# A change to a kernel

A Trainium2 kernel in raw Bass for eight cores. Each change is traced through the code before it is run; then its result is given, and at the end why.

## The inputs

From the reference program:

~~~python
D_MODEL = 1024
BATCH = 8
SEQ = 4096
DEPTH = 1
HEAD_DIM = 64
CONV_WIDTH = D_MODEL // 2
CONV_K = 3
LRU_WIDTH = D_MODEL
LRU_HEADS = LRU_WIDTH // HEAD_DIM
LRU_CONV_K = 4
LRU_C = 8.0
MIX_WIDTH = CONV_WIDTH + LRU_WIDTH
IN_COLS = 3 * CONV_WIDTH + 2 * LRU_WIDTH
D_FF = 4 * D_MODEL
EPS = 1e-6
def setup_inputs(seed: int = 0) -> dict:
    key = jax.random.key(seed)
    ks = jax.random.split(key, 20)
    L = DEPTH
    nrm = jax.random.normal
    x = nrm(ks[0], (BATCH, SEQ, D_MODEL), jnp.float32)
    norm_mix_g = 1.0 + 0.02 * nrm(ks[1], (L, D_MODEL), jnp.float32)
    w_in = nrm(ks[2], (L, D_MODEL, IN_COLS), jnp.float32) * D_MODEL ** -0.5
    conv_w = nrm(ks[3], (L, CONV_K, CONV_WIDTH), jnp.float32) * CONV_K ** -0.5
    rnn_conv_w = nrm(ks[4], (L, LRU_CONV_K, LRU_WIDTH), jnp.float32) * LRU_CONV_K ** -0.5
    rnn_conv_b = 0.01 * nrm(ks[5], (L, LRU_WIDTH), jnp.float32)
    w_a = nrm(ks[6], (L, LRU_HEADS, HEAD_DIM, HEAD_DIM), jnp.float32) * HEAD_DIM ** -0.5
    b_a = 0.01 * nrm(ks[7], (L, LRU_WIDTH), jnp.float32)
    w_x = nrm(ks[8], (L, LRU_HEADS, HEAD_DIM, HEAD_DIM), jnp.float32) * HEAD_DIM ** -0.5
    b_x = 0.01 * nrm(ks[9], (L, LRU_WIDTH), jnp.float32)
    a_c = jax.random.uniform(ks[10], (L, LRU_WIDTH), jnp.float32, 0.9, 0.999)
    s = a_c ** (1.0 / LRU_C)
    lru_lambda = jnp.log(s) - jnp.log1p(-s)
    g_norm_conv = 1.0 + 0.02 * nrm(ks[11], (L, CONV_WIDTH), jnp.float32)
    g_norm_rnn = 1.0 + 0.02 * nrm(ks[12], (L, LRU_WIDTH), jnp.float32)
    w_out = nrm(ks[13], (L, MIX_WIDTH, D_MODEL), jnp.float32) * MIX_WIDTH ** -0.5
    norm_mlp_g = 1.0 + 0.02 * nrm(ks[14], (L, D_MODEL), jnp.float32)
    w_mlp_in = nrm(ks[15], (L, D_MODEL, D_FF), jnp.float32) * D_MODEL ** -0.5
    w_mlp_out = nrm(ks[16], (L, D_FF, D_MODEL), jnp.float32) * D_FF ** -0.5
    final_norm_g = 1.0 + 0.02 * nrm(ks[17], (D_MODEL,), jnp.float32)
    return {"x": x, "norm_mix_g": norm_mix_g, "w_in": w_in, "conv_w": conv_w,
            "rnn_conv_w": rnn_conv_w, "rnn_conv_b": rnn_conv_b,
            "w_a": w_a, "b_a": b_a, "w_x": w_x, "b_x": b_x,
            "lru_lambda": lru_lambda, "g_norm_conv": g_norm_conv,
            "g_norm_rnn": g_norm_rnn, "w_out": w_out, "norm_mlp_g": norm_mlp_g,
            "w_mlp_in": w_mlp_in, "w_mlp_out": w_mlp_out,
            "final_norm_g": final_norm_g}
~~~

## The kernel

This version passes the check below. Parts that the changes do not touch are left out, as marked.

~~~python
import contextlib
import numpy as np
import concourse.bass as bass
import concourse.mybir as mybir
from concourse.bass_utils import run_bass_kernel_spmd
F32 = mybir.dt.float32
BF16 = mybir.dt.bfloat16
AF = mybir.ActivationFunctionType
ALU = mybir.AluOpType
AX = mybir.AxisListType
SEQ = 4096
D = 1024
T = 512
NC = SEQ // T
# ... lines 15 to 17 left out
NXH, NACC, NTI, NSQ, NRT = 2, 3, 2, 2, 2
CONV12 = [(kind, i) for i in range(3) for kind in ("gc", "v", "gb")]
CONV12[8:] = [("gc", 3), ("gb", 2), ("v", 3), ("gb", 3)]
# ... lines 21 to 28 stand in the diff
PV_BA = 52
PV_BX = 60
PV_LAM = 68
PV_GC = 76
PV_GR = 80
PV_GMIX = 88
PV_GMLP = 96
PV_GFIN = 104
NPV = 112
# ... lines 38 to 44 stand in the diff
    for t in range(7):
        n = {1: 3, 4: 4}.get(t, 2)
        out += [("xr", t)] + n * W + [CONV12[t]] + (5 - n) * W
    out += [("xr", 7)] + W + [CONV12[7]] + W + [CONV12[8]] + W + CONV12[9:11] + 2 * W + CONV12[11:] + 8 * W
    for j in range(8):
        out += [("wo", j)] + W * (j < 4)
    out += 4 * W
# ... lines 52 to 57 stand in the diff
            if c > 0:
                units.append(("W", n))
            n += 1
        elif c < NC and (u[0] != "gel" or c + 1 < NC):
            units.append(u)
    return units
def program_order():
    ev = []
    def put(when, kind, c, i):
        ev.append((when, len(ev), kind, c, i))
    def gelu_unit(end, c, i):
        put(end - COST["gel"], "gel", c, i)
        put(end + 0.2, "gelu", c, i)
        if i % 4 == 3:
            put(end + 0.1, "ldM", c, i // 4)
    for m in range(4):
        put(-1.0, "ldX", 0, m)
    for k in range(8):
# ... lines 76 to 108 stand in the diff
                    put(end + 0.05, "relu", s, i)
                    put(end + 0.05, "z", s, i)
                else:
                    put(end + 0.05, "add", s, i)
# ... lines 113 to 115 left out
                if i % 16 in MLP_NEXT:
                    put(end + 0.1, "ldW", s, i)
                    for k in MLP_NEXT[i % 16]:
                        n = 4 * (i // 16) + k
                        if s == 0 and n < 16:
# ... lines 121 to 126 stand in the diff
                put(end + 1.2, "his", c, i)
                put(end + 1.1, "taps", c, i)
                put(end + 3.6, "xrb", c, i)
                put(end + 5.6, "bd", c, i)
                u = end + 8.1
                put(u + 0.05, "exp1", c, i)
                put(u + 0.05, "ln1", c, i)
                put(u + 1.8, "exp2", c, i)
                put(u + 3.4, "ln2", c, i)
                put(u + 4.1, "st1", c, i)
                put(u + 5.6, "exp3", c, i)
                put(u + 5.4, "st2", c, i)
                put(u + 9.6, "hst", c, i)
                put(u + 8.5, "y", c, i)
                put(u + 10.3, "sqR", c, i)
                put(u + 12.8, "ssR", c, i)
                if i == 7:
                    put(u + 12.7, "rsR", c, 0)
                    for j in range(8):
                        put(u + 15.1 + 0.8 * j, "ysR", c, j)
                    if c + 1 < NC:
                        for k in range(8):
                            put(end + 9.3 + 1.7 * k, "sqA", c + 1, k)
                            put(end + 11.5 + 1.7 * k, "ssA", c + 1, k)
                        put(end + 26.0, "rsA", c + 1, 0)
            elif kind == "gc":
# ... lines 153 to 158 left out
            elif kind == "gb":
# ... lines 160 to 166 left out
            elif kind == "wo":
                put(end - COST["wo"], "wo", c, i)
# ... lines 169 to 171 left out
                if c + 1 < NC:
# ... lines 173 to 178 left out
        base += length
        if s >= 0:
            put(base + 4.0, "rsF", s, 0)
            for k in range(8):
                put(base + 5.6 + 0.9 * k, "fin", s, k)
                if k % 2:
                    put(base + 6.6 + 0.9 * k, "store", s, k // 2)
# ... lines 186 to 192 stand in the diff
    return [(kind, c, i) for _, _, kind, c, i in ev]
PLAN = program_order()
SQUARES = {"sqA": "ssA", "sqB": "ssB", "sqF": "ssF", "sqR": "ssR"}
SQ_NO = {(SQUARES[kind], c, i): n for n, (kind, c, i) in enumerate(p for p in PLAN if p[0] in SQUARES)}
assert list(SQ_NO) == [p for p in PLAN if p[0] in SQUARES.values()]
def build():
    nc = bass.Bass("TRN2", target_bir_lowering=False)
    x_d = nc.dram_tensor("x", [NC, 128, 8, T], F32, kind="ExternalInput").ap()
    wf_d = nc.dram_tensor("wf", [NBLK, 128, 4096], F32, kind="ExternalInput").ap()
    bd_d = nc.dram_tensor("bd", [128, 2048], F32, kind="ExternalInput").ap()
    pv_d = nc.dram_tensor("pv", [128, NPV], F32, kind="ExternalInput").ap()
    y_d = nc.dram_tensor("y", [NC, 128, 8, T], F32, kind="ExternalOutput").ap()
    ws_d = nc.dram_tensor("ws", [NBLK, 128, 4096], BF16, kind="Internal").ap()
    with contextlib.ExitStack() as es:
        def sb(name, shape, dt):
            return es.enter_context(nc.sbuf_tensor("s_" + name, shape, dt))
        def sem(name):
            return es.enter_context(nc.semaphore(name))
        mring = [sb(f"mring{i}", [128, 4096], BF16) for i in range(NMIX)]
        fring = [sb(f"fring{i}", [128, 4096], BF16) for i in range(NMLP)]
        X = [sb(f"x{b}", [128, 8, T], F32) for b in range(3)]
        zb = sb("z", [128, 8, T], BF16)
        hTa = sb("hTa", [128, 8, T], BF16)
        hTb = sb("hTb", [128, 8, T], BF16)
        ybf = sb("ybf", [128, 12, T], BF16)
        gl = sb("gl", [128, 8, T], F32)
        yc = sb("yc", [128, 4, T], F32)
        xh_t = [sb(f"xh{i}", [128, 516], F32) for i in range(NXH)]
        acc_t = [sb(f"acc{i}", [128, T], F32) for i in range(NACC)]
        ti_t = [sb(f"ti{i}", [128, T], F32) for i in range(NTI)]
        tr_t = [sb(f"tr{i}", [128, T], F32) for i in range(NTI)]
        a_t = [sb(f"a{i}", [128, T], F32) for i in range(NTI)]
        cvh = sb("cvh", [128, 516], F32)
        xrb = [sb(f"xrb{i}", [128, T], BF16) for i in range(2)]
        sq = [sb(f"sq{i}", [128, T], BF16) for i in range(NSQ)]
        rt = [sb(f"rt{i}", [128, T], F32) for i in range(NRT)]
        rsR = sb("rsR", [128, T], F32)
        rsA = rsF = sb("rsAF", [128, T], F32)
        rsB = rsC = sb("rsBC", [128, T], F32)
        bda = sb("bda", [128, 8, 128], BF16)
        bdx = sb("bdx", [128, 8, 128], BF16)
        pv = sb("pv", [128, NPV], F32)
# ... lines 235 to 241 left out
        hstate = sb("hstate", [128, 8], F32)
        mean1024 = sb("mean1024", [128, 128], BF16)
        banks = [es.enter_context(nc.psum_tensor(f"bank{i}", [128, 512], F32)) for i in range(8)]
        bdst = gl[:, 0:4, :].rearrange("p a (b c) -> p (a b) c", c=128)
        d_pv, d_bd = sem("d_pv"), sem("d_bd")
        d_cast = [sem(f"d_cast{i}") for i in range(NBLK)]
        d_m1 = [sem(f"d_m1{i}") for i in range(10)]
        d_mr = [sem(f"d_mr{i}") for i in range(NMIX)]
        d_f1 = [sem(f"d_f1{i}") for i in range(NMLP)]
        d_fr = [sem(f"d_fr{i}") for i in range(NMLP)]
        d_x = [[sem(f"d_x{b}_{m}") for m in range(4)] for b in range(3)]
        d_y = [[sem(f"d_y{b}_{m}") for m in range(4)] for b in range(3)]
        g_set, v_set, a_set = sem("g_set"), sem("v_set"), sem("a_set")
        p_win, p_bd, p_ss, p_ssC, p_wo, p_W = sem("p_win"), sem("p_bd"), sem("p_ss"), sem("p_ssC"), sem("p_wo"), sem("p_W")
        a_sq, a_csq = sem("a_sq"), sem("a_csq")
        a_rsA, a_rsB, a_rsF, a_rsR, a_rsC = (sem("a_rs" + n) for n in "ABFRC")
        a_gel, a_xh, a_tap, a_xrb, a_lru = sem("a_gel"), sem("a_xh"), sem("a_tap"), sem("a_xrb"), sem("a_lru")
# ... lines 259 to 267 stand in the diff
            if n < 7:
                return fring[n - 3], d_m1[n], 16
            slot = (n - 7) % NMIX
            if n < 10:
                return mring[slot], d_m1[n], 16
            return mring[slot], d_mr[slot], 16 * ((n - 10) // NMIX + 1)
        def mlp_in(n):
            slot = n % NMLP
# ... lines 276 to 283 stand in the diff
                def load_mix(n):
                    if n < 10 * NC:
                        blk = n % 10
# ... lines 287 to 289 left out
                def load_mlp(n):
                    if n < 16 * NC:
# ... lines 292 to 304 left out
                    e.dma_start(out=ws_d[10 + n], in_=fring[slot][:]).then_inc(d_cast[10 + n], 16)
                e.dma_start(out=pv[:], in_=pv_d).then_inc(d_pv, 16)
                for kind, c, i in PLAN:
# ... lines 308 to 313 stand in the diff
                    elif kind == "ldM" and c > 0:
                        e.wait_ge(p_win, 28 * c + 4 * i + 4)
                        load_mix(10 * c + i + NMIX)
                    elif kind == "keepM":
# ... lines 318 to 330 left out
                    elif kind == "keepW":
                        keep_mlp(i)
                    elif kind == "store":
                        e.wait_ge(v_fin, 8 * c + 2 * i + 2)
                        e.dma_start(out=y_d[c][:, 2 * i:2 * i + 2, :], in_=X[c % 3][:, 2 * i:2 * i + 2, :]).then_inc(d_y[c % 3][i], 16)
                for b in range(3):
                    for m in range(4):
# ... lines 338 to 349 stand in the diff
                        e.wait_ge(v_cv, 4 * c + i + 1)
                    else:
                        e.wait_ge(v_cy, 4 * c + i + 1)
# ... lines 353 to 357 left out
                for kind, c, i in PLAN:
                    if kind == "ssA":
                        if i == 0 and c > 0:
                            e.wait_ge(a_lru, 9 * (8 * c - 1) + 2)
                        add_square(banks[3], kind, c, i)
                    elif kind == "ssB":
                        if i == 0:
                            e.wait_ge(a_rsR, 2 * c + 1)
                        add_square(banks[4], kind, c, i)
                    elif kind == "ssR":
                        if i == 0 and c > 0:
                            e.wait_ge(a_rsB, 2 * c - 1)
                        add_square(banks[4], kind, c, i)
                    elif kind == "ssF":
                        if i == 0:
                            e.wait_ge(a_rsC, 2 * min(c + 1, NC - 1) + 1)
                        add_square(banks[2], kind, c, i)
                    elif kind == "ssC":
                        e.wait_ge(a_lru, 9 * (8 * c + 7) + 1)
                        for k in range(4):
# ... lines 378 to 397 stand in the diff
                        e.wait_ge(a_xrb, J + 1)
                        if i > 0:
                            e.wait_ge(a_lru, 9 * J - 7)
                        else:
                            e.wait_ge(a_rsA, 2 * c + 1)
                            if c == 0:
                                e.wait_ge(v_set, 6)
# ... lines 405 to 408 left out
                        e.matmul(banks[2][:], lhsT=bda[:, i, :], rhs=xrb[i % 2][:], start=True, stop=True)
                        e.matmul(banks[3][:], lhsT=bdx[:, i, :], rhs=xrb[i % 2][:], start=True, stop=True).then_inc(p_bd, 1)
                    elif kind == "wo":
                        if i == 0:
                            for k in range(3):
# ... lines 414 to 420 stand in the diff
                            if i == 0 and k == 0:
                                e.wait_ge(v_ysC, 4 * c + 4)
                            elif i == 0 and k >= 4:
                                e.wait_ge(v_ysR, 8 * c + k - 3)
                            wv = mix_in(10 * c + 7 + k // 4)[0][:].rearrange("p (k c) -> p k c", k=4)
                            mm = e.matmul(banks[i % 2][:], lhsT=wv[:, k % 4, i * 128:(i + 1) * 128], rhs=ybf[:, k, :], start=(k == 0), stop=(k == 11))
                        mm.then_inc(p_wo, 1)
# ... lines 428 to 439 stand in the diff
                            if g % 4 == 0:
                                e.wait_ge(loaded, count)
                            if i == 0:
                                e.wait_ge(v_hnB, 8 * c + 8)
                            wv = fring[slot][:].rearrange("p (k c) -> p k c", k=8)
                            f0 = g % 4 * 128
                            for k in range(8):
                                mm = e.matmul(bank[:], lhsT=wv[:, k, f0:f0 + 128], rhs=hTb[:, k, :], start=(k == 0), stop=(k == 7))
                        else:
                            j = g - 8
                            if g == 8:
                                for k in (2, 3):
                                    slot, loaded, count = mlp_in(16 * c + 4 * q + k)
# ... lines 453 to 459 stand in the diff
                        mm.then_inc(p_W, 1)
            @block.scalar
            def _(e):
                def act(out, in_, func, **kw):
                    return e.activation(out=out, in_=in_, func=func, **kw)
                def square(kind, c, i, src):
                    n = SQ_NO[SQUARES[kind], c, i]
                    if n >= NSQ:
                        e.wait_ge(p_ss, n + 1 - NSQ)
                    act(sq[n % NSQ][:], src, AF.Square).then_inc(a_sq, 1)
                def rsqrt(rs, bank, done, c, scale=1.0):
                    act(rs[:], bank[:], AF.Ln, bias=EPS, scale=scale).then_inc(done, 1)
                    e.wait_ge(done, 2 * c + 1)
                    act(rs[:], rs[:], AF.Exp, scale=-0.5).then_inc(done, 1)
                e.wait_ge(d_pv, 16)
                act(tmp8[:], pv[:, PV_LAM:PV_LAM + 8], AF.Exp, scale=-1.0).then_inc(a_set, 1)
                e.wait_ge(a_set, 1)
                act(tmp8[:], tmp8[:], AF.Ln, bias=1.0).then_inc(a_set, 1)
                for kind, c, i in PLAN:
                    if kind == "sqA":
                        e.wait_ge(d_x[c % 3][i // 2], 16 * (c // 3 + 1))
                        square(kind, c, i, X[c % 3][:, i, :])
                    elif kind == "sqB":
                        e.wait_ge(v_wo, 8 * c + i + 1)
                        square(kind, c, i, X[c % 3][:, i, :])
                    elif kind == "sqF":
                        e.wait_ge(v_add, 32 * c + 24 + i + 1)
# ... lines 487 to 493 stand in the diff
                            e.wait_ge(p_wo, 8 * c)
                        act(ybf[:, i, :], yc[:, i, :], AF.Square).then_inc(a_csq, 1)
                    elif kind == "rsA":
                        e.wait_ge(p_ss, SQ_NO["ssA", c, 7] + 1)
                        if c >= 3:
                            e.wait_ge(v_fin, 8 * (c - 2))
                        elif c > 0:
                            e.wait_ge(v_hnA, 8 * c)
                        rsqrt(rsA, banks[3], a_rsA, c)
                    elif kind == "rsB":
                        e.wait_ge(p_ss, SQ_NO["ssB", c, 7] + 1)
                        e.wait_ge(v_ysC, 4 * c + 4)
                        rsqrt(rsB, banks[4], a_rsB, c)
                    elif kind == "rsF":
                        e.wait_ge(p_ss, SQ_NO["ssF", c, 7] + 1)
                        e.wait_ge(v_hnA, 8 * min(c + 3, NC))
                        if c > 0:
                            e.wait_ge(v_fin, 8 * c)
                        rsqrt(rsF, banks[2], a_rsF, c)
                    elif kind == "rsR":
                        e.wait_ge(p_ss, SQ_NO["ssR", c, 7] + 1)
                        if c > 0:
                            e.wait_ge(v_ysR, 8 * c)
                        rsqrt(rsR, banks[4], a_rsR, c)
                    elif kind == "rsC":
                        e.wait_ge(p_ssC, 4 * c + 4)
                        if c > 0:
# ... lines 521 to 551 stand in the diff
                        if J >= NTI:
                            e.wait_ge(v_st, 3 * (J - NTI) + 3)
                        act(tr_t[i % NTI][:], banks[2][:], AF.Exp, bias=nba[:, i:i + 1], scale=-1.0).then_inc(a_lru, 1)
                        act(ti_t[i % NTI][:], banks[3][:], AF.Exp, bias=nbx[:, i:i + 1], scale=-1.0).then_inc(a_lru, 1)
                    elif kind == "ln1":
                        J = 8 * c + i
                        tr, ti = tr_t[i % NTI][:], ti_t[i % NTI][:]
                        e.wait_ge(a_lru, 9 * J + 1)
                        act(tr, tr, AF.Ln, bias=1.0).then_inc(a_lru, 1)
                        e.wait_ge(a_lru, 9 * J + 2)
                        act(ti, ti, AF.Ln, bias=1.0).then_inc(a_lru, 1)
                    elif kind == "exp2":
                        J = 8 * c + i
                        tr = tr_t[i % NTI][:]
                        e.wait_ge(a_lru, 9 * J + 3)
                        act(tr, tr, AF.Exp, scale=-1.0).then_inc(a_lru, 1)
                        e.wait_ge(a_lru, 9 * J + 5)
                        act(a_t[i % NTI][:], tr, AF.Exp, scale=coef[:, i:i + 1]).then_inc(a_lru, 1)
                        act(tr, tr, AF.Exp, scale=coef2[:, i:i + 1]).then_inc(a_lru, 1)
                    elif kind == "ln2":
                        J = 8 * c + i
                        tr = tr_t[i % NTI][:]
                        e.wait_ge(a_lru, 9 * J + 7)
                        act(tr, tr, AF.Ln, bias=1.0, scale=-1.0).then_inc(a_lru, 1)
                    elif kind == "exp3":
                        J = 8 * c + i
                        ti = ti_t[i % NTI][:]
                        e.wait_ge(v_st, 3 * J + 1)
# ... lines 580 to 595 stand in the diff
                def stt(out, in0, scalar, in1, op0, op1):
                    return e.scalar_tensor_tensor(out=out, in0=in0, scalar=scalar, in1=in1, op0=op0, op1=op1)
                def times(out, in_, k):
                    return e.tensor_scalar(out=out, in0=in_, scalar1=k, scalar2=None, op0=ALU.mult)
                e.wait_ge(d_pv, 16)
                times(nba[:], pv[:, PV_BA:PV_BA + 8], -1.0).then_inc(v_set, 1)
                times(nbx[:], pv[:, PV_BX:PV_BX + 8], -1.0).then_inc(v_set, 1)
                e.wait_ge(a_set, 2)
                times(coef[:], tmp8[:], -8.0).then_inc(v_set, 1)
                times(coef2[:], tmp8[:], -16.0).then_inc(v_set, 1)
                e.wait_ge(d_bd, 16)
                for k, bd in enumerate((bda, bdx)):
                    e.tensor_copy(out=bd[:], in_=bdst[:, 8 * k:8 * k + 8, :]).then_inc(v_set, 1)
                for kind, c, i in PLAN:
                    xs = X[c % 3][:, i % 8, :]
                    if kind == "hnA":
                        e.wait_ge(a_rsA, 2 * c + 2)
# ... lines 613 to 622 stand in the diff
                                e.wait_ge(v_tap, 3 * J + n)
                            stt(acc, xh[:, k:k + T], pv[:, PV_RW + k * 8 + i:PV_RW + k * 8 + i + 1], acc, ALU.mult, ALU.add).then_inc(v_tap, 1)
                    elif kind == "st1":
                        J = 8 * c + i
                        ti = ti_t[i % NTI][:]
                        e.wait_ge(a_lru, 9 * J + 8)
# ... lines 629 to 635 stand in the diff
                        if c > 0:
                            e.wait_ge(g_hst, J - 7)
                        e.tensor_tensor_scan(out=acc, data0=a_t[i % NTI][:], data1=ti, initial=hstate[:, i:i + 1],
                                             op0=ALU.mult, op1=ALU.add).then_inc(v_st, 1)
                    elif kind == "ysR":
# ... lines 641 to 656 stand in the diff
                        cw = [pv[:, PV_CW + k * 4 + i:PV_CW + k * 4 + i + 1] for k in range(3)]
                        e.wait_ge(v_cv, I + 1)
                        e.wait_ge(g_prA, I + 1)
                        times(y, cvh[:, 2:514], cw[2]).then_inc(v_ct, 1)
                        e.wait_ge(v_ct, 3 * I + 1)
                        stt(y, cvh[:, 1:513], cw[1], y, ALU.mult, ALU.add).then_inc(v_ct, 1)
                        e.wait_ge(v_ct, 3 * I + 2)
# ... lines 664 to 673 stand in the diff
                            e.wait_ge(p_wo, 8 * c)
                        stt(ybf[:, i, :], yc[:, i, :], pv[:, PV_GC + i:PV_GC + i + 1], rsC[:], ALU.mult, ALU.mult).then_inc(v_ysC, 1)
                    elif kind == "woe":
                        e.wait_ge(p_wo, 8 * c + i + 1)
                        e.tensor_tensor(out=xs, in0=banks[i % 2][:], in1=xs, op=ALU.add).then_inc(v_wo, 1)
                    elif kind == "hnB":
                        e.wait_ge(a_rsB, 2 * c + 2)
# ... lines 681 to 692 stand in the diff
                        e.tensor_tensor(out=xs, in0=banks[5 + (64 * c + i) % 3][:], in1=xs, op=ALU.add).then_inc(v_add, 1)
                    elif kind == "fin":
                        e.wait_ge(a_rsF, 2 * c + 2)
                        stt(xs, xs, pv[:, PV_GFIN + i:PV_GFIN + i + 1], rsF[:], ALU.mult, ALU.mult).then_inc(v_fin, 1)
            @block.gpsimd
            def _(e):
# ... lines 699 to 710 stand in the diff
                        e.wait_ge(d_cast[10 + n - NMLP], 16)
                    slot = n % NMLP
# ... lines 713 to 719 stand in the diff
                e.memset(hstate[:], 0.0).then_inc(g_set, 1)
                e.wait_ge(g_set, 4)
                for kind, c, i in PLAN:
                    J, I = 8 * c + i, 4 * c + i
                    if kind == "pre":
# ... lines 725 to 728 left out
                        e.tensor_copy(out=xh_t[i % NXH][:, 0:3], in_=histB[:, i, :]).then_inc(g_pre, 1)
                    elif kind == "his":
                        e.wait_ge(a_xh, J + 1)
                        e.wait_ge(g_pre, J + 1)
                        e.tensor_copy(out=histB[:, i, :], in_=xh_t[i % NXH][:, 512:515]).then_inc(g_his, 1)
                    elif kind == "ldM" and c == 0:
# ... lines 735 to 738 left out
                    elif kind == "ldW" and c == 0:
                        for k in MLP_NEXT[i % 16]:
                            if 4 * (i // 16) + k < 16:
# ... lines 742 to 752 stand in the diff
                        if c > 0:
                            e.wait_ge(g_hsA, I - 3)
                        e.tensor_copy(out=cvh[:, 0:2], in_=histA[:, i, :]).then_inc(g_prA, 1)
                    elif kind == "hsA":
# ... lines 757 to 762 stand in the diff
    def cols(v):
        return np.ascontiguousarray(v.reshape(-1, 128).T)
# ... lines 765 to 770 left out
    pv = np.ascontiguousarray(np.concatenate(parts, axis=1).astype(np.float32))
    assert pv.shape == (128, NPV), pv.shape
    return pv
def _weight_blocks(w_in, w_out, w1, w2):
    blocks = []
    wv = w_in.reshape(8, 128, 28, 128).transpose(1, 0, 2, 3)
    for n in range(7):
        blocks.append(wv[:, :, ORDER28[4 * n:4 * n + 4], :].reshape(128, 4096))
    wv = w_out.reshape(3, 4, 128, 1024)
    for n in range(3):
        blocks.append(wv[n].transpose(1, 0, 2).reshape(128, 4096))
# ... lines 782 to 789 left out
def _block_diagonal(w_a, w_x):
    out = np.zeros((128, 2, 8, 128), np.float32)
    for i, w in enumerate((w_a, w_x)):
# ... lines 793 to 795 left out
def _by_channel(x):
    return np.ascontiguousarray(x.reshape(NC, T, 8, 128).transpose(0, 3, 2, 1))
def _by_token(y):
    return np.ascontiguousarray(y.transpose(0, 3, 2, 1)).reshape(SEQ, D)
def kernel(x, norm_mix_g, w_in, conv_w, rnn_conv_w, rnn_conv_b, w_a, b_a, w_x, b_x, lru_lambda,
# ... lines 801 to 803 left out
    pv = _pack_params(f(conv_w), f(rnn_conv_w), f(rnn_conv_b), f(b_a), f(b_x), f(lru_lambda),
                      f(g_norm_conv), f(g_norm_rnn), f(norm_mix_g), f(norm_mlp_g), f(final_norm_g))
    shared = {
        "wf": _weight_blocks(f(w_in)[0], f(w_out)[0], f(w_mlp_in)[0], f(w_mlp_out)[0]),
        "bd": _block_diagonal(f(w_a)[0], f(w_x)[0]), "pv": pv,
# ... lines 809 to 814 left out
~~~

## The check

Each version is built for the chip and then run in the instruction-level simulator with its race detector on. The run must end, and the outputs must be finite and agree with the reference within bounds. A version can fail by a data race, a semaphore race, a deadlock, NaN or inf, wrong values, a read of memory that it has not written, or a refusal by the build. The simulator fills memory that was never written with NaN and refuses most reads of bytes that still belong to an earlier tile. The race detector takes semaphore waits and drains, with what follows from them, as order. Queue order serves between TensorE's matmuls and transposes, except in the row-tile case below; on another engine it does not order a compute instruction's write after an earlier compute instruction's read, whatever the distance. It also counts as data races, when nothing orders them, two engines on one PSUM bank and 32-partition quadrant, reads included; two matmuls from different row tiles of one tiling mode into one bank and quadrant; and two Pool instructions in which different Q7 cores both read or both write the same 16 partitions, the cores being counted from each operand's start partition. A wait on an engine's compute instruction covers its earlier compute instructions. Most reads of SBUF or PSUM bytes last written under another tensor's name are refused, padding included.

## Change 1, to the kernel above

~~~diff
--- before.py
+++ after.py
@@ -21,8 +21,15 @@
 SEQ20 = [u for t in range(8) for u in (("xr", t), CONV12[t])] + CONV12[8:]
 COLUMN = {"xr": 12, "gc": 4, "v": 8, "gb": 0}
 ORDER28 = list(range(20, 28)) + [COLUMN[k] + i for k, i in SEQ20]
-POS = {**{("gel", j): j for j in range(8)}, **{k: 8 + n for n, k in enumerate(SEQ20)}}
+ORDER = [("gel", j) for j in range(8)] + SEQ20
+POS = {u: n for n, u in enumerate(ORDER)}
 POS_KINDS = ("gel", "xr", "gc", "v", "gb")
+FIRST = [("xr", 0), ("gc", 0), ("xr", 1), ("v", 0)] + ORDER[0:4] + [("xr", 2), ("gb", 0)] + ORDER[4:8]
+FIRST += [u for u in SEQ20 if u not in FIRST]
+FIRST_CASTS = (2, 0, 3, 1, 4, 5, 6)
+NTH = [{u: n for n, u in enumerate(FIRST)}] + [POS] * (NC - 1)
+USED = [1 + max(NTH[0][u] for u in ORDER[4 * b:4 * b + 4]) for b in range(7)]
+TURN = [(0, 1, 5, 6, 7)] + [(0, 1)] * (NC - 1)
 PV_CW = 0
 PV_RW = 12
 PV_RB = 44
@@ -38,7 +45,7 @@
 NBLK = 26
 MLP_NEXT = {3: (4,), 7: (5,), 15: (6, 7)}
 MLP_FREE = [16 * (n // 4) + (4, 8, 16, 16)[n % 4] for n in range(16)]
-COST = {"W": 1.73, "xr": 1.73, "gc": 1.73, "v": 1.73, "gb": 1.73, "gel": 1.73, "wo": 2.6}
+COST = {"W": 1.73, "xr": 1.73, "gc": 1.73, "v": 1.73, "gb": 1.73, "gel": 1.73, "gel0": 1.73, "wo": 2.6}
 def pe_units(c):
     W = [("W", 0)]
     out = []
@@ -52,6 +59,8 @@
     for j in range(8):
         out += [("gel", j)] + W
     assert out.count(W[0]) == 64
+    if c == 0:
+        out = [("gel0", i) if kind == "gel" else (kind, i) for kind, i in FIRST] + out[out.index(("wo", 0)):]
     units, n = [], 0
     for u in out:
         if u[0] == "W":
@@ -76,33 +85,40 @@
         put(0.8 * k, "sqA", 0, k)
         put(0.8 * k + 2.5, "ssA", 0, k)
         put(9.5 + 0.8 * k, "hnA", 0, k)
-        gelu_unit(18.0 + 1.8 * k, 0, k)
+        put(56.0 + 0.7 * k, "gelu", 0, k)
     put(9.0, "rsA", 0, 0)
     for n in range(7):
-        put(22.0 + 6.5 * n, "keepM", 0, n)
+        put(22.0 + 6.5 * n, "keepM", 0, FIRST_CASTS[n])
     for k in range(3):
         put(72.0 + 6.5 * k, "keepM", 0, 7 + k)
-    base = 35.0
+    base = 18.0
     for c in range(NC + 1):
         s = c - 1
         at = {}
         now = base
         for kind, i in pe_units(c):
             now += COST[kind]
-            if c == 0 and kind == "xr":
-                now += 5.5
+            if c == 0 and kind == "xr" and i >= 3:
+                now = max(now, at["xr", i - 1] + 8.0)
             elif c == 0 and kind == "wo" and i == 0:
-                now = at["xr", 7] + 36.0
+                now = at["xr", 7] + 30.0
             at[kind, i] = now
         length = now - base
+        if c == 0:
+            for b in range(7):
+                end = max(at["gel0" if kind == "gel" else kind, i] for kind, i in ORDER[4 * b:4 * b + 4])
+                put(end + 0.05, "ldM", 0, b)
+                if b >= 3:
+                    put(end + 14.0, "keepW", 0, b - 3)
         for (kind, i), end in at.items():
             if kind in POS_KINDS and kind != "gel":
                 put(end - COST[kind], kind, c, i)
                 pos = POS[kind, i]
-                if pos % 4 == 3:
+                if c > 0 and pos % 4 == 3:
                     put(end + 0.05, "ldM", c, pos // 4)
-                    if c == 0 and pos // 4 >= 3:
-                        put(end + 14.0, "keepW", 0, pos // 4 - 3)
+            if kind == "gel0":
+                put(end - COST[kind], "gel", 0, i)
+                put(end + 0.2, "gcp", 0, i)
             if kind == "W":
                 put(end - COST["W"], "W", s, i)
                 if i % 16 < 8:
@@ -121,6 +137,37 @@
                             put(end + 9.0, "keepW", 0, n)
             elif kind == "gel":
                 gelu_unit(end, c + 1, i)
+            elif kind == "xr" and c == 0:
+                put(end - 1.0, "pre", c, i)
+                put(end + 0.2, "xh", c, i)
+                put(end + 1.2, "his", c, i)
+                put(end + 1.1, "taps", c, i)
+                put(end + 3.6, "xrb", c, i)
+                put(end + 5.6, "bd", c, i)
+                u = end + 8.1
+                if i:
+                    u = max(u, u0 + 7.8)
+                u0 = u
+                put(u + 0.05, "exp1", c, i)
+                put(u + 0.05, "ln1", c, i)
+                put(u + 1.8, "exp2", c, i)
+                put(u + 3.4, "ln2", c, i)
+                put(u + 4.1, "st1", c, i)
+                put(u + 5.6, "exp3", c, i)
+                put(u + 5.4, "st2", c, i)
+                put(u + 9.6, "hst", c, i)
+                u = max(u, 54.0 + 1.3 * i)
+                put(u + 9.7, "y", c, i)
+                put(u + 10.3, "sqR", c, i)
+                put(u + 12.8, "ssR", c, i)
+                if i == 7:
+                    put(u + 12.7, "rsR", c, 0)
+                    for j in range(8):
+                        put(u + 15.1 + 0.8 * j, "ysR", c, j)
+                    for k in range(8):
+                        put(u + 1.2 + 1.7 * k, "sqA", c + 1, k)
+                        put(u + 3.4 + 1.7 * k, "ssA", c + 1, k)
+                    put(u + 17.9, "rsA", c + 1, 0)
             elif kind == "xr":
                 put(end - 1.0, "pre", c, i)
                 put(end + 0.2, "xh", c, i)
@@ -186,7 +233,7 @@
         for m in range(4):
             if c == 0:
                 put(45.0 + m, "ldX", 1, m)
-                put(base + 5.0 + m, "ldX", 2, m)
+                put(base - 24.0 + m, "ldX", 2, m)
             elif c + 2 < NC:
                 put(base + 20.0 + m, "ldX", c + 2, m)
     ev.sort()
@@ -259,9 +306,10 @@
         a_gc, a_rl = sem("a_gc"), sem("a_rl")
         v_hnA, v_hnB, v_tap, v_st = sem("v_hnA"), sem("v_hnB"), sem("v_tap"), sem("v_st")
         v_cv, v_ct, v_cy, v_ysR, v_ysC = sem("v_cv"), sem("v_ct"), sem("v_cy"), sem("v_ysR"), sem("v_ysC")
-        v_wo, v_z, v_add, v_fin = sem("v_wo"), sem("v_z"), sem("v_add"), sem("v_fin")
+        v_gcp, v_t0 = sem("v_gcp"), sem("v_t0")
+        v_wo, v_add, v_fin = sem("v_wo"), sem("v_add"), sem("v_fin")
         g_pre, g_his, g_hst, g_y = sem("g_pre"), sem("g_his"), sem("g_hst"), sem("g_y")
-        g_prA, g_hsA = sem("g_prA"), sem("g_hsA")
+        g_prA, g_hsA, g_z = sem("g_prA"), sem("g_hsA"), sem("g_z")
         def mix_in(n):
             if n < 3:
                 return mring[n], d_m1[n], 16
@@ -276,8 +324,14 @@
             if n < 16:
                 return slot, d_f1[slot], 16 * (n // NMLP + 1)
             return slot, d_fr[slot], 16 * len(range(16 + (slot - 16) % NMLP, n + 1, NMLP))
-        def ffn_no(s, i):
+        def relu_no(s, i):
             return 32 * s + 8 * (i // 16) + i % 8
+        def lru_tiles(c, i):
+            if c == 0:
+                return X[2][:, i, :], X[2][:, i, :]
+            return acc_t[(8 * c + i) % NACC][:], gl[:, i, :]
+        def win_bank(c, n):
+            return banks[TURN[c][n % len(TURN[c])]]
         with nc.Block() as block:
             @block.sync
             def _(e):
@@ -308,6 +362,8 @@
                     if kind == "ldX":
                         if c >= 3:
                             e.wait_ge(d_y[c % 3][i], 16 * (c // 3))
+                        if c == 2:
+                            e.wait_ge(v_ysR, 8)
                         e.dma_start(out=X[c % 3][:, 2 * i:2 * i + 2, :], in_=x_d[c][:, 2 * i:2 * i + 2, :]).then_inc(d_x[c % 3][i], 16)
                         if c == 0 and i == 3:
                             e.dma_start(out=bdst, in_=bd_d.rearrange("p (a c) -> p a c", c=128)).then_inc(d_bd, 16)
@@ -338,12 +394,16 @@
                         e.wait_ge(d_y[b][m], 16 * len(range(b, NC, 3)))
             @block.tensor
             def _(e):
-                def wait_taken_out(c, pos):
-                    kind, i = ("gel", pos) if pos < 8 else SEQ20[pos - 8]
-                    if kind == "gel":
+                def wait_taken_out(c, n):
+                    kind, i = (ORDER if c else FIRST)[n]
+                    if kind == "gel" and c == 0:
+                        e.wait_ge(v_gcp, i + 1)
+                    elif kind == "gel":
                         e.wait_ge(a_gel, 8 * c + i + 1)
+                    elif kind == "xr" and c == 0:
+                        e.wait_ge(a_xh, i + 1)
                     elif kind == "xr":
-                        e.wait_ge(a_tap, 8 * c + i + 1)
+                        e.wait_ge(a_tap, 8 * (c - 1) + i + 1)
                     elif kind == "gc":
                         e.wait_ge(a_gc, 4 * c + i + 1)
                     elif kind == "v":
@@ -378,20 +438,20 @@
                             e.wait_ge(a_csq, 4 * c + k + 1)
                             e.matmul(banks[2][:], lhsT=mean1024[:], rhs=ybf[:, k, :], start=(k == 0), stop=(k == 3)).then_inc(p_ssC, 1)
                     elif kind in POS_KINDS:
-                        pos = POS[kind, i]
+                        pos, n = POS[kind, i], NTH[c][kind, i]
                         tile, loaded, count = mix_in(10 * c + pos // 4)
-                        if pos % 4 == 0:
+                        if pos % 4 == 0 or c == 0:
                             e.wait_ge(loaded, count)
-                        if pos == 0:
+                        if n == 0:
                             e.wait_ge(v_hnA, 8 * c + 8)
-                        if pos >= 2:
-                            wait_taken_out(c, pos - 2)
+                        if n >= len(TURN[c]):
+                            wait_taken_out(c, n - len(TURN[c]))
                         elif c > 0:
-                            e.wait_ge(v_wo, 8 * (c - 1) + 7 + pos)
+                            e.wait_ge(v_wo, 8 * (c - 1) + 7 + n)
                         wv = tile[:].rearrange("p (k c) -> p k c", k=8)
                         k0 = pos % 4 * 128
                         for k in range(8):
-                            mm = e.matmul(banks[pos % 2][:], lhsT=wv[:, k, k0:k0 + 128], rhs=hTa[:, k, :], start=(k == 0), stop=(k == 7))
+                            mm = e.matmul(win_bank(c, n)[:], lhsT=wv[:, k, k0:k0 + 128], rhs=hTa[:, k, :], start=(k == 0), stop=(k == 7))
                         mm.then_inc(p_win, 1)
                     elif kind == "bd":
                         J = 8 * c + i
@@ -414,7 +474,7 @@
                                 _, loaded, count = mix_in(10 * c + 7 + k)
                                 e.wait_ge(loaded, count)
                         if i < 2:
-                            wait_taken_out(c, 26 + i)
+                            wait_taken_out(c, max(n for n in range(28) if TURN[c][n % len(TURN[c])] == i))
                         else:
                             e.wait_ge(v_wo, 8 * c + i - 1)
                         for k in range(12):
@@ -428,12 +488,14 @@
                     elif kind == "W":
                         q, g = i // 16, i % 16
                         u = 64 * c + i
-                        if u >= 3:
+                        if u < 3:
+                            wait_taken_out(0, max(n for n in range(28) if TURN[0][n % 5] == 5 + u))
+                        else:
                             s3, i3 = (u - 3) // 64, (u - 3) % 64
                             if i3 % 16 < 8:
-                                e.wait_ge(a_rl, ffn_no(s3, i3) + 1)
+                                e.wait_ge(a_rl, relu_no(s3, i3) + 1)
                             else:
-                                e.wait_ge(v_add, ffn_no(s3, i3) + 1)
+                                e.wait_ge(v_add, relu_no(s3, i3) + 1)
                         bank = banks[5 + u % 3]
                         if g < 8:
                             slot, loaded, count = mlp_in(16 * c + 4 * q + g // 4)
@@ -453,7 +515,7 @@
                                     e.wait_ge(loaded, count)
                             for f in range(8):
                                 if g == 8:
-                                    e.wait_ge(v_z, 32 * c + 8 * q + f + 1)
+                                    e.wait_ge(g_z, 32 * c + 8 * q + f + 1)
                                 slot = (16 * c + 4 * q + 2 + f // 4) % NMLP
                                 wv = fring[slot][:].rearrange("p (k c) -> p k c", k=4)
                                 mm = e.matmul(bank[:], lhsT=wv[:, f % 4, j * 128:(j + 1) * 128], rhs=zb[:, f, :], start=(f == 0), stop=(f == 7))
@@ -487,7 +549,7 @@
                         square(kind, c, i, X[c % 3][:, i, :])
                     elif kind == "sqR":
                         e.wait_ge(g_y, 8 * c + i + 1)
-                        square(kind, c, i, gl[:, i, :])
+                        square(kind, c, i, lru_tiles(c, i)[1])
                     elif kind == "csq":
                         e.wait_ge(v_cy, 4 * c + i + 1)
                         if c > 0:
@@ -521,31 +583,36 @@
                             e.wait_ge(v_hnB, 8 * c)
                         rsqrt(rsC, banks[2], a_rsC, c, scale=2.0)
                     elif kind == "gelu":
+                        if c == 0:
+                            e.wait_ge(v_gcp, i + 1)
+                            act(gl[:, i, :], gl[:, i, :], AF.Gelu_apprx_tanh).then_inc(a_gel, 1)
+                            continue
                         e.wait_ge(p_win, 28 * c + i + 1)
-                        if c > 0:
+                        if c == 1:
+                            e.wait_ge(g_y, i + 1)
+                        else:
                             e.wait_ge(v_ysR, 8 * (c - 1) + i + 1)
-                        elif i == 0:
-                            e.wait_ge(v_set, 6)
-                        act(gl[:, i, :], banks[i % 2][:], AF.Gelu_apprx_tanh).then_inc(a_gel, 1)
+                        act(gl[:, i, :], win_bank(c, i)[:], AF.Gelu_apprx_tanh).then_inc(a_gel, 1)
                     elif kind == "xh":
                         J = 8 * c + i
-                        pos = POS["xr", i]
-                        e.wait_ge(p_win, 28 * c + pos + 1)
+                        n = NTH[c]["xr", i]
+                        e.wait_ge(p_win, 28 * c + n + 1)
                         if J >= 2:
                             e.wait_ge(v_tap, 3 * (J - 1))
                             e.wait_ge(g_his, J - 1)
-                        act(xh_t[i % NXH][:, 3:515], banks[pos % 2][:], AF.Copy).then_inc(a_xh, 1)
-                        if J >= NACC:
-                            e.wait_ge(g_y, J - NACC + 1)
-                            e.wait_ge(g_hst, J - NACC + 1)
-                        act(acc_t[J % NACC][:], banks[pos % 2][:], AF.Identity, scale=pv[:, PV_RW + 24 + i:PV_RW + 25 + i],
-                            bias=pv[:, PV_RB + i:PV_RB + i + 1]).then_inc(a_tap, 1)
+                        act(xh_t[i % NXH][:, 3:515], win_bank(c, n)[:], AF.Copy).then_inc(a_xh, 1)
+                        if c > 0:
+                            if J >= 8 + NACC:
+                                e.wait_ge(g_y, J - NACC + 1)
+                                e.wait_ge(g_hst, J - NACC + 1)
+                            act(lru_tiles(c, i)[0], win_bank(c, n)[:], AF.Identity, scale=pv[:, PV_RW + 24 + i:PV_RW + 25 + i],
+                                bias=pv[:, PV_RB + i:PV_RB + i + 1]).then_inc(a_tap, 1)
                     elif kind == "xrb":
                         J = 8 * c + i
                         e.wait_ge(v_tap, 3 * J + 3)
                         if J >= 2:
                             e.wait_ge(p_bd, J - 1)
-                        act(xrb[i % 2][:], acc_t[J % NACC][:], AF.Copy).then_inc(a_xrb, 1)
+                        act(xrb[i % 2][:], lru_tiles(c, i)[0], AF.Copy).then_inc(a_xrb, 1)
                     elif kind == "exp1":
                         J = 8 * c + i
                         e.wait_ge(p_bd, J + 1)
@@ -580,16 +647,16 @@
                         act(ti, ti, AF.Exp).then_inc(a_lru, 1)
                     elif kind == "gcc":
                         I = 4 * c + i
-                        pos = POS["gc", i]
-                        e.wait_ge(p_win, 28 * c + pos + 1)
+                        n = NTH[c]["gc", i]
+                        e.wait_ge(p_win, 28 * c + n + 1)
                         if c > 0:
                             e.wait_ge(v_ysC, 4 * (c - 1) + i + 1)
-                        act(yc[:, i, :], banks[pos % 2][:], AF.Copy).then_inc(a_gc, 1)
+                        act(yc[:, i, :], win_bank(c, n)[:], AF.Copy).then_inc(a_gc, 1)
                     elif kind == "relu":
-                        n = ffn_no(c, i)
+                        n = relu_no(c, i)
                         e.wait_ge(p_W, 64 * c + i + 1)
                         if n >= NRT:
-                            e.wait_ge(v_z, n + 1 - NRT)
+                            e.wait_ge(g_z, n + 1 - NRT)
                         act(rt[n % NRT][:], banks[5 + (64 * c + i) % 3][:], AF.Relu).then_inc(a_rl, 1)
             @block.vector
             def _(e):
@@ -613,10 +680,20 @@
                         if c > 0 and i == 0:
                             e.wait_ge(p_win, 28 * c)
                         stt(hTa[:, i, :], xs, pv[:, PV_GMIX + i:PV_GMIX + i + 1], rsA[:], ALU.mult, ALU.mult).then_inc(v_hnA, 1)
+                    elif kind == "gcp":
+                        n = NTH[0]["gel", i]
+                        e.wait_ge(p_win, n + 1)
+                        e.tensor_copy(out=gl[:, i, :], in_=win_bank(0, n)[:]).then_inc(v_gcp, 1)
                     elif kind == "taps":
                         J = 8 * c + i
-                        xh, acc = xh_t[i % NXH], acc_t[J % NACC][:]
-                        e.wait_ge(a_tap, J + 1)
+                        xh, acc = xh_t[i % NXH], lru_tiles(c, i)[0]
+                        if c == 0:
+                            e.wait_ge(a_xh, i + 1)
+                            e.tensor_scalar(out=acc, in0=xh[:, 3:515], scalar1=pv[:, PV_RW + 24 + i:PV_RW + 25 + i],
+                                            scalar2=pv[:, PV_RB + i:PV_RB + i + 1], op0=ALU.mult, op1=ALU.add).then_inc(v_t0, 1)
+                            e.wait_ge(v_t0, i + 1)
+                        else:
+                            e.wait_ge(a_tap, 8 * (c - 1) + i + 1)
                         e.wait_ge(g_pre, J + 1)
                         for n, k in enumerate((2, 1, 0)):
                             if n:
@@ -629,7 +706,7 @@
                         stt(ti, tr_t[i % NTI][:], 0.5, ti, ALU.mult, ALU.subtract).then_inc(v_st, 1)
                     elif kind == "st2":
                         J = 8 * c + i
-                        ti, acc = ti_t[i % NTI][:], acc_t[J % NACC][:]
+                        ti, acc = ti_t[i % NTI][:], lru_tiles(c, i)[0]
                         e.wait_ge(a_lru, 9 * J + 9)
                         e.tensor_tensor(out=ti, in0=ti, in1=acc, op=ALU.mult).then_inc(v_st, 1)
                         e.wait_ge(v_st, 3 * J + 2)
@@ -641,16 +718,16 @@
                         e.wait_ge(a_rsR, 2 * c + 2)
                         if c > 0 and i == 0:
                             e.wait_ge(p_wo, 8 * c)
-                        stt(ybf[:, 4 + i, :], gl[:, i, :], pv[:, PV_GR + i:PV_GR + i + 1], rsR[:], ALU.mult, ALU.mult).then_inc(v_ysR, 1)
+                        stt(ybf[:, 4 + i, :], lru_tiles(c, i)[1], pv[:, PV_GR + i:PV_GR + i + 1], rsR[:], ALU.mult, ALU.mult).then_inc(v_ysR, 1)
                     elif kind == "cv":
                         I = 4 * c + i
-                        pos = POS["v", i]
-                        e.wait_ge(p_win, 28 * c + pos + 1)
+                        n = NTH[c]["v", i]
+                        e.wait_ge(p_win, 28 * c + n + 1)
                         e.wait_ge(a_gc, I + 1)
                         if I > 0:
                             e.wait_ge(g_hsA, I)
                             e.wait_ge(v_ct, 3 * I)
-                        e.tensor_tensor(out=cvh[:, 2:514], in0=banks[pos % 2][:], in1=yc[:, i, :], op=ALU.mult).then_inc(v_cv, 1)
+                        e.tensor_tensor(out=cvh[:, 2:514], in0=win_bank(c, n)[:], in1=yc[:, i, :], op=ALU.mult).then_inc(v_cv, 1)
                     elif kind == "ctap":
                         I = 4 * c + i
                         y = yc[:, i, :]
@@ -664,10 +741,10 @@
                         stt(y, cvh[:, 0:512], cw[0], y, ALU.mult, ALU.add).then_inc(v_ct, 1)
                     elif kind == "cy":
                         I = 4 * c + i
-                        pos = POS["gb", i]
-                        e.wait_ge(p_win, 28 * c + pos + 1)
+                        n = NTH[c]["gb", i]
+                        e.wait_ge(p_win, 28 * c + n + 1)
                         e.wait_ge(v_ct, 3 * I + 3)
-                        e.tensor_tensor(out=yc[:, i, :], in0=banks[pos % 2][:], in1=yc[:, i, :], op=ALU.mult).then_inc(v_cy, 1)
+                        e.tensor_tensor(out=yc[:, i, :], in0=win_bank(c, n)[:], in1=yc[:, i, :], op=ALU.mult).then_inc(v_cy, 1)
                     elif kind == "ysC":
                         e.wait_ge(a_rsC, 2 * c + 2)
                         if c > 0 and i == 0:
@@ -681,12 +758,8 @@
                         if c > 0 and i == 0:
                             e.wait_ge(p_W, 64 * (c - 1) + 56)
                         stt(hTb[:, i, :], xs, pv[:, PV_GMLP + i:PV_GMLP + i + 1], rsB[:], ALU.mult, ALU.mult).then_inc(v_hnB, 1)
-                    elif kind == "z":
-                        n = ffn_no(c, i)
-                        e.wait_ge(a_rl, n + 1)
-                        e.tensor_tensor(out=zb[:, i % 8, :], in0=rt[n % NRT][:], in1=rt[n % NRT][:], op=ALU.mult).then_inc(v_z, 1)
                     elif kind == "add":
-                        n = ffn_no(c, i)
+                        n = relu_no(c, i)
                         e.wait_ge(p_W, 64 * c + i + 1)
                         if i >= 16:
                             e.wait_ge(v_add, n - 7)
@@ -699,12 +772,12 @@
                 def first_mix(n):
                     tile, loaded, _ = mix_in(n)
                     if n >= 7:
-                        e.wait_ge(p_win, 4 * (n - 7) + 4)
+                        e.wait_ge(p_win, USED[n - 7])
                         e.wait_ge(d_cast[n - 7], 16)
                     e.dma_start(out=tile[:], in_=wf_d[n]).then_inc(loaded, 16)
                 def first_mlp(n):
                     if n < NMLP:
-                        e.wait_ge(p_win, 4 * (n + 3) + 4)
+                        e.wait_ge(p_win, USED[n + 3])
                         e.wait_ge(d_cast[n + 3], 16)
                     else:
                         e.wait_ge(p_W, MLP_FREE[n - NMLP])
@@ -713,7 +786,7 @@
                     e.dma_start(out=fring[slot][:], in_=wf_d[10 + n]).then_inc(d_f1[slot], 16)
                 e.memset(mean1024[:], 1.0 / 1024).then_inc(g_set, 1)
                 e.wait_ge(d_x[0][3], 16)
-                for n in range(7):
+                for n in FIRST_CASTS:
                     first_mix(n)
                 e.memset(histA[:], 0.0).then_inc(g_set, 1)
                 e.memset(histB[:], 0.0).then_inc(g_set, 1)
@@ -742,11 +815,14 @@
                                 first_mlp(4 * (i // 16) + k)
                     elif kind == "hst":
                         e.wait_ge(v_st, 3 * J + 3)
-                        e.tensor_copy(out=hstate[:, i:i + 1], in_=acc_t[J % NACC][:, T - 1:T]).then_inc(g_hst, 1)
+                        e.tensor_copy(out=hstate[:, i:i + 1], in_=lru_tiles(c, i)[0][:, T - 1:T]).then_inc(g_hst, 1)
                     elif kind == "y":
                         e.wait_ge(v_st, 3 * J + 3)
                         e.wait_ge(a_gel, J + 1)
-                        e.tensor_tensor(out=gl[:, i, :], in0=acc_t[J % NACC][:], in1=gl[:, i, :], op=ALU.mult).then_inc(g_y, 1)
+                        acc, product = lru_tiles(c, i)
+                        if c == 0:
+                            e.wait_ge(g_hst, i + 1)
+                        e.tensor_tensor(out=product, in0=acc, in1=gl[:, i, :], op=ALU.mult).then_inc(g_y, 1)
                     elif kind == "prA":
                         if I > 0:
                             e.wait_ge(v_ct, 3 * I)
@@ -757,6 +833,10 @@
                         e.wait_ge(v_cv, I + 1)
                         e.wait_ge(g_prA, I + 1)
                         e.tensor_copy(out=histA[:, i, :], in_=cvh[:, 512:514]).then_inc(g_hsA, 1)
+                    elif kind == "z":
+                        n = relu_no(c, i)
+                        e.wait_ge(a_rl, n + 1)
+                        e.tensor_tensor(out=zb[:, i % 8, :], in0=rt[n % NRT][:], in1=rt[n % NRT][:], op=ALU.mult).then_inc(g_z, 1)
     return nc
 def _pack_params(conv_w, rnn_conv_w, rnn_conv_b, b_a, b_x, lru_lambda, g_norm_conv, g_norm_rnn,
                  g_mix, g_mlp, g_fin):
~~~

### Trace

1. Hunks in order.
- Tables: `ORDER`, `FIRST`, `FIRST_CASTS`, `NTH`, `USED`, `TURN`; chunk 0 gets its own order of the 28 input units and five banks.
- `pe_units` and `program_order`: `gel0` units, new chunk-0 times, `gcp` events, `ldM`/`keepW` per block, `ldX 2` moved.
- Semaphores: `v_gcp`, `v_t0`, `g_z` added, `v_z` removed. `ffn_no` becomes `relu_no`; `lru_tiles` and `win_bank` are new.
- Sync: `ldX` of chunk 2 waits `v_ysR` 8.
- Tensor: `wait_taken_out`, bank choice, `wo` and first `W` waits, `g_z`.
- Scalar: in-place Gelu on `gl` for chunk 0, `a_tap` only for c>0.
- Vector: `gcp`, a first tap into `X[2]`, `z` removed.
- Pool: `USED` waits, cast order, `y` into `X[2]`, `z` added.

2. Tables. `FIRST` places xr0 0, gc0 1, xr1 2, v0 3, gel0-3 4-7, xr2 8, gb0 9, gel4-7 10-13, xr3 14, gc1 15, xr4 16, v1 17, xr5 18, gb1 19, xr6 20, gc2 21, xr7 22, v2 23, gc3 24, gb2 25, v3 26, gb3 27. Blocks are cut from `ORDER`, so `USED` = 8, 14, 4, 16, 20, 24, 28. Block 7 overwrites the tile of block 0 after `p_win` 8, the count of gel3. Each reuse waits for its block's last reader.

3. Block loading. The cast order is 2,0,3,1,4,5,6, with a separate `d_m1[n]` each, and chunk 0 waits `loaded` at every unit (`if pos % 4 == 0 or c == 0`). `ldM` events come at about 25 (b=2), 31.9 (0), 42.3 (1) and 45.7 (3); `keepM` is at 22 (2), 28.5 (0), 35 (3) and 41.5 (1). Each cast that Pool awaits is queued earlier on sync. The bodies of chunk-0 `ldM` and of `keepM` are left out.

4. PSUM turns. Unit n≥5 waits on unit n-5: n=5 on `a_xh` 1, n=8 on `v_cv` 1, n=9 on `v_gcp` 1, n=14 on `v_cy` 1, n=27 on xr7, `a_xh` 8. Each kind's index rises along `FIRST`, so the counts fit. In chunk 0 only the `Copy` reads an xr bank, so `a_xh` suffices. Could `wo` or `W` meet a late reader? Bank 0 last holds n=25 and bank 1 n=26; banks 5, 6, 7 last hold 27, 23, 24. The `max(...)` expressions give these. For chunk 1, banks 0 and 1 wait `v_wo` 7 and 8.

5. `gcp` writes `gl`, whose first half is `bdst`, read by Vector's own setup copies. The old `v_set` wait is gone; is the write ordered after that read? Queue order does not count here. `gcp` waits `p_win` n+1; unit 0 waited `v_hnA` 8; the `hnA` increments follow the `bdst` copies on Vector. A wait on an engine's compute instruction covers its earlier compute instructions, so the chain orders them. `bd` keeps its own `v_set` 6 wait.

6. `gl` onwards: Scalar waits `v_gcp` i+1 and rewrites in place; Pool's `y` waits `a_gel`; chunk 1's Gelu waits `g_y` i+1, correct since chunk 0's product is in `X[2]`. Chunk 1 stores its product in `gl`, and chunk 2 waits `v_ysR` 9+i.

7. `X[2]` as accumulator. The first writer is `tensor_scalar` over all 512 columns, after `a_xh`; its scalars are two fp32 `[P,1]` operands, which the Trainium skill's scalar-operand page allows. The next tap waits `v_t0` i+1. `xrb` waits `v_tap`; the scan reaches it behind that read through `p_bd` and `a_lru`. Pool's `hst` reads the last column, then `y` overwrites in place: a write after a read on one queue, guarded by `e.wait_ge(g_hst, i + 1)`. Planned `hst` precedes `y`, so Pool does not wait on itself. `sqR` waits `g_y`; `ysR` waits `a_rsR`, which follows every square.

8. Can the DMA for chunk 2 strike early? It waits `v_ysR` 8, covering `ysR`, and through it the Scalar, Pool and Vector readers. Could sync stick? xr3 ends at 43.95 and xr4..xr7 at 51.95, 59.95, 67.95, 75.95; u for i=7 is 84.05, `ysR` runs 99.15 to 104.75, and `ldX 2` stands near 114. The chunk-0 stores of blocks 7-9 (to 85) and `keepW` 3 (98.6) precede it. No cycle appears.

9. Counts. `a_tap` now starts at chunk 1, and both visible waiters use 8(c-1)+i+1. `acc_t` is fresh for J=8, 9, 10; from J=11 the wait is `g_y` and `g_hst` ≥ J-2, covering J-3. `xh_t` reuse waits `v_tap` 3(J-1), which covers the earlier `v_t0` instruction too.

10. The square-order assertion. `sqR` stands at 64.3, 65.6, 66.9, 68.2, 70.35, 78.35, 86.35, 94.35 and its sum 2.5 later; `sqA` of chunk 1 at 85.25 + 1.7k with its sum 2.2 later. An inversion needs `sqA` within 0.3 after `sqR`. The nearest is 86.35 against 86.95, with sums 88.85 and 89.15. The order holds.

11. Engine-order cycles in chunk 0. `bd` 1 at 28.8 needs `exp1` 0 at 27.9; `bd` 2 at 39.2 needs `exp1` 1 at 35.7; `bd` 4 at 57.6 needs `exp1` 3 at 52.1. `rsR` at 96.75 waits on `ssR` 7 at 96.85, whose square was queued on Scalar at 94.35, and the sums before it need squares no later than 93.75. `woe` follows `wo` 0's end at 105.95, after the last `ysR` at 104.75. The `ysC` placement is left out; in later chunks `wo` 0 ends 16.4 after gb3, against 21.35 here, so a placement relative to gb3 has more room.

12. `z` on Pool. Operands are SBUF `rt` and `zb`, no PSUM, all from partition 0. It waits `a_rl` n+1; `relu` reuses `rt` after `g_z` n-1; PE waits `g_z` 32c+8q+f+1, e.g. q=0, f=7: 8. Could the next group's `z` overwrite `zb` under a matmul? Its `relu` waits `p_W` of a `W` issued after all eight readers, and `p_W` covers them. On Pool, `relu` and `z` of one unit precede that unit's `ldW`, so the cast wait cannot hold up its own `z`. Leftover `v_z` or `ffn_no` in omitted lines cannot be ruled out; every printed use is converted.

13. Weighing. No printed line leaves a hazard open. The riskiest new accesses are `gcp` onto the staged `bdst`, closed by `e.wait_ge(p_win, n + 1)` through `v_hnA`, and the DMA into the borrowed `X[2]`, closed by `e.wait_ge(v_ysR, 8)`. The remaining risk is a queue cycle through omitted event times. The forecast is that it passes.

Verdict before the run: it passes the check (chance of passing: 84 in 100).

### Result

The version passed the check. It also gave the right result on a Trainium2 chip.

## Why change 1 passed

A near version deadlocked:

~~~text
DeadlockException: Deadlock detected!
simulate(): machine quiescent with 5 timeline(s) still parked — deadlock:
  Core 0: PL waits for an instruction of its own.
  Core 0: PL is stuck at I-16401 (EventSemaphore, just before kernel.py:799): g_hst (Sem212) is 4 and must be >= 5. PL I-16407 (TensorCopy, kernel.py:792) would add 1, but comes 6 instructions after this wait, on the same engine; 59 more instructions would add to it.
  Core 0: DVE is stuck at I-13625 (EventSemaphore, just before kernel.py:638): a_lru (Sem193) is 52 and must be >= 53. ACT I-9871 (Activation, kernel.py:500) would add 1, but comes 4 instructions after I-9867, where ACT is stuck; 523 more instructions would add to it.
[cut]
~~~

From that version to this one:

~~~diff
--- before.py
+++ after.py
@@ -138,5 +138,5 @@
             elif kind == "gel":
                 gelu_unit(end, c + 1, i)
-            elif kind == "xr":
+            elif kind == "xr" and c == 0:
                 put(end - 1.0, "pre", c, i)
                 put(end + 0.2, "xh", c, i)
@@ -146,5 +146,5 @@
                 put(end + 5.6, "bd", c, i)
                 u = end + 8.1
-                if c == 0 and i:
+                if i:
                     u = max(u, u0 + 7.8)
                 u0 = u
@@ -157,6 +157,32 @@
                 put(u + 5.4, "st2", c, i)
                 put(u + 9.6, "hst", c, i)
-                if c == 0:
-                    u = max(u, 54.0 + 1.3 * i)
+                u = max(u, 54.0 + 1.3 * i)
+                put(u + 9.7, "y", c, i)
+                put(u + 10.3, "sqR", c, i)
+                put(u + 12.8, "ssR", c, i)
+                if i == 7:
+                    put(u + 12.7, "rsR", c, 0)
+                    for j in range(8):
+                        put(u + 15.1 + 0.8 * j, "ysR", c, j)
+                    for k in range(8):
+                        put(u + 1.2 + 1.7 * k, "sqA", c + 1, k)
+                        put(u + 3.4 + 1.7 * k, "ssA", c + 1, k)
+                    put(u + 17.9, "rsA", c + 1, 0)
+            elif kind == "xr":
+                put(end - 1.0, "pre", c, i)
+                put(end + 0.2, "xh", c, i)
+                put(end + 1.2, "his", c, i)
+                put(end + 1.1, "taps", c, i)
+                put(end + 3.6, "xrb", c, i)
+                put(end + 5.6, "bd", c, i)
+                u = end + 8.1
+                put(u + 0.05, "exp1", c, i)
+                put(u + 0.05, "ln1", c, i)
+                put(u + 1.8, "exp2", c, i)
+                put(u + 3.4, "ln2", c, i)
+                put(u + 4.1, "st1", c, i)
+                put(u + 5.6, "exp3", c, i)
+                put(u + 5.4, "st2", c, i)
+                put(u + 9.6, "hst", c, i)
                 put(u + 8.5, "y", c, i)
                 put(u + 10.3, "sqR", c, i)
~~~

In chunk 0 Pool's `y` waits on Pool's own `hst`: `y` overwrites `X[2]` in place after `hst` has read its last column, so the code adds `e.wait_ge(g_hst, i + 1)` for `c == 0`. The wait can be met only if `hst` i is queued before `y` i.

For i=4, `xr` ends at 51.95, so u is 60.05 and `hst` stands at 69.65. The floor 54.0 + 1.3·4 = 59.2 does not lift u. `put(u + 9.7, "y", c, i)` gives 69.75, 0.1 later.

The near version kept `put(u + 8.5, "y", c, i)`: 68.55, ahead of `hst`. Its message fits exactly: "PL waits for an instruction of its own", `g_hst` "is 4 and must be >= 5", with the increment from I-16407, 6 instructions later. Units 0 to 3 escaped because the floor lifted their `y`; for i=3 it stood at 66.4 against 61.65. The vector wait for `a_lru` 53, which is 9·5+8, is `st1` of unit 5; that stall is likely downstream, since the message is cut.

Later chunks keep 8.5 safely, because there `y` writes `gl` and has no `g_hst` wait. The rule comes from the code and the message: a wait that stands ahead of the increment it needs, on the same in-order queue, never ends.

The trace in hindsight. The forecast was right. Step 7 decided it: "Planned `hst` precedes `y`, so Pool does not wait on itself" is true, but it was stated without the times, 69.65 against 69.75 for i=4. Step 13 then named two other accesses as riskiest and left this one out.

Step 12 is false in "On Pool, `relu` and `z` of one unit precede": `relu` is issued in the `@block.scalar` body; only `z` and `ldW` are Pool's there. The queue conclusion stands, with `z` at +0.05 and `ldW` at +0.1.

Steps 3, 11 and 12 rested partly on left-out lines (chunk-0 `ldM`, `keepM`, `ysC`, leftover names); the pass settles those doubts for the simulator, and the correct chip result was reported separately.

To carry over. When a change adds a wait on an engine's own semaphore and a timed plan sets the queue order, compute both planned times for every unit, above all the first unit that a `max` floor no longer lifts.
